# A change to a kernel

A Trainium2 kernel in raw Bass for eight cores. Each change is traced through the code before it is run; then its result is given, and at the end why.

## The reference

~~~python
import jax, jax.numpy as jnp
from jax import lax
import numpy as np
D_MODEL = 2048
BATCH = 16
SEQ = 2048
DEPTH = 2
D_MIX = D_MODEL
GROUP_DIM = 128
N_GROUPS = D_MIX // GROUP_DIM
MLA_WIDTH = D_MIX // 2
V_HEAD_DIM = 128
MLA_HEADS = MLA_WIDTH // V_HEAD_DIM
QK_NOPE_DIM = 128
QK_ROPE_DIM = 64
Q_LORA_RANK = 512
KV_LORA_RANK = 512
ROPE_THETA = 10000.0
Q_BLOCK = 128
CONF_WIDTH = D_MIX // 4
CONF_KERNEL = 31
SC_WIDTH = D_MIX - MLA_WIDTH - CONF_WIDTH
SC_KERNEL = 3
D_FF = 256 * ((8 * D_MODEL // 3 + 255) // 256)
IN_WIDTH = Q_LORA_RANK + KV_LORA_RANK + QK_ROPE_DIM + 2 * CONF_WIDTH + 3 * SC_WIDTH
RMS_EPS = 1e-6
LN_EPS = 1e-5
kernel_name = "hymba_mla_conformer_shortconv_macaron"
def rms_norm(x, g):
    xf = x.astype(jnp.float32)
    y = xf * lax.rsqrt(jnp.mean(xf * xf, axis=-1, keepdims=True) + RMS_EPS)
    return (y * g.astype(jnp.float32)).astype(x.dtype)
def layer_norm(x, g, b):
    xf = x.astype(jnp.float32)
    mu = jnp.mean(xf, axis=-1, keepdims=True)
    d = xf - mu
    var = jnp.mean(d * d, axis=-1, keepdims=True)
    return (d * lax.rsqrt(var + LN_EPS) * g.astype(jnp.float32) + b.astype(jnp.float32)).astype(x.dtype)
def swiglu(x, w_gate, w_up, w_down):
    return (jax.nn.silu(x @ w_gate) * (x @ w_up)) @ w_down
def causal_depthwise_conv(x, w):
    k, c = w.shape
    return lax.conv_general_dilated(
        x, w[:, None, :], window_strides=(1,), padding=[(k - 1, 0)],
        dimension_numbers=("NWC", "WIO", "NWC"), feature_group_count=c)
def rope_tables(seq):
    inv = 1.0 / (ROPE_THETA ** (jnp.arange(0, QK_ROPE_DIM, 2, dtype=jnp.float32) / QK_ROPE_DIM))
    ang = jnp.arange(seq, dtype=jnp.float32)[:, None] * inv[None, :]
    return jnp.cos(ang), jnp.sin(ang)
def apply_rope(x, cos, sin):
    xf = x.astype(jnp.float32)
    half = xf.shape[-1] // 2
    x1, x2 = xf[..., :half], xf[..., half:]
    return jnp.concatenate([x1 * cos - x2 * sin, x2 * cos + x1 * sin], axis=-1).astype(x.dtype)
def mla(c_q, c_kv, k_rope, q_norm, w_uq, kv_norm, w_ukv, cos, sin):
    b, s, _ = c_q.shape
    q = (rms_norm(c_q, q_norm) @ w_uq).reshape(b, s, MLA_HEADS, QK_NOPE_DIM + QK_ROPE_DIM)
    q_nope = q[..., :QK_NOPE_DIM]
    q_rope = apply_rope(q[..., QK_NOPE_DIM:], cos[:, None, :], sin[:, None, :])
    k_rope = apply_rope(k_rope, cos, sin)
    kv = (rms_norm(c_kv, kv_norm) @ w_ukv).reshape(b, s, MLA_HEADS, QK_NOPE_DIM + V_HEAD_DIM)
    k_nope, v = kv[..., :QK_NOPE_DIM], kv[..., QK_NOPE_DIM:]
    scale = (QK_NOPE_DIM + QK_ROPE_DIM) ** -0.5
    outs = []
    for i in range(s // Q_BLOCK):
        q0, q1 = i * Q_BLOCK, (i + 1) * Q_BLOCK
        sc = (jnp.einsum("bqhd,bkhd->bhqk", q_nope[:, q0:q1], k_nope[:, :q1])
              + jnp.einsum("bqhr,bkr->bhqk", q_rope[:, q0:q1], k_rope[:, :q1]))
        sc = sc.astype(jnp.float32) * scale
        qpos = q0 + jnp.arange(Q_BLOCK)[:, None]
        kpos = jnp.arange(q1)[None, :]
        sc = jnp.where(kpos <= qpos, sc, -jnp.inf)
        p = jax.nn.softmax(sc, axis=-1).astype(v.dtype)
        outs.append(jnp.einsum("bhqk,bkhd->bqhd", p, v[:, :q1]))
    o = jnp.concatenate(outs, axis=1)
    return o.reshape(b, s, MLA_HEADS * V_HEAD_DIM)
def conformer_conv(a, g, dw_w, dw_b, ln_g, ln_b):
    u = a * jax.nn.sigmoid(g)
    u = causal_depthwise_conv(u, dw_w) + dw_b
    u = layer_norm(u, ln_g, ln_b)
    return jax.nn.silu(u)
def short_conv(b_gate, c_gate, xs, w):
    return b_gate * causal_depthwise_conv(c_gate * xs, w)
def setup_inputs(seed: int = 0) -> dict:
    key = jax.random.key(seed)
    ks = jax.random.split(key, 24)
    f32 = jnp.float32
    L = DEPTH
    def w(k, shape, fan_in):
        return jax.random.normal(k, shape, f32) * (fan_in ** -0.5)
    def gain(k, shape):
        return 1.0 + 0.02 * jax.random.normal(k, shape, f32)
    def small(k, shape):
        return 0.02 * jax.random.normal(k, shape, f32)
    return {
        "x": jax.random.normal(ks[0], (BATCH, SEQ, D_MODEL), f32),
        "ffn1_norm": gain(ks[1], (L, D_MODEL)),
        "ffn1_w_gate": w(ks[2], (L, D_MODEL, D_FF), D_MODEL),
        "ffn1_w_up": w(ks[3], (L, D_MODEL, D_FF), D_MODEL),
        "ffn1_w_down": w(ks[4], (L, D_FF, D_MODEL), D_FF),
        "mix_norm": gain(ks[5], (L, D_MODEL)),
        "w_in": w(ks[6], (L, D_MODEL, IN_WIDTH), D_MODEL),
        "q_norm": gain(ks[7], (L, Q_LORA_RANK)),
        "w_uq": w(ks[8], (L, Q_LORA_RANK, MLA_HEADS * (QK_NOPE_DIM + QK_ROPE_DIM)), Q_LORA_RANK),
        "kv_norm": gain(ks[9], (L, KV_LORA_RANK)),
        "w_ukv": w(ks[10], (L, KV_LORA_RANK, MLA_HEADS * (QK_NOPE_DIM + V_HEAD_DIM)), KV_LORA_RANK),
        "conf_dw_w": w(ks[11], (L, CONF_KERNEL, CONF_WIDTH), CONF_KERNEL),
        "conf_dw_b": small(ks[12], (L, CONF_WIDTH)),
        "conf_ln_g": gain(ks[13], (L, CONF_WIDTH)),
        "conf_ln_b": small(ks[14], (L, CONF_WIDTH)),
        "sc_w": w(ks[15], (L, SC_KERNEL, SC_WIDTH), SC_KERNEL),
        "mix_out_norm": gain(ks[16], (L, N_GROUPS, GROUP_DIM)),
        "w_o": w(ks[17], (L, D_MIX, D_MODEL), D_MIX),
        "ffn2_norm": gain(ks[18], (L, D_MODEL)),
        "ffn2_w_gate": w(ks[19], (L, D_MODEL, D_FF), D_MODEL),
        "ffn2_w_up": w(ks[20], (L, D_MODEL, D_FF), D_MODEL),
        "ffn2_w_down": w(ks[21], (L, D_FF, D_MODEL), D_FF),
        "final_norm": gain(ks[22], (D_MODEL,)),
    }
def reference(x, ffn1_norm, ffn1_w_gate, ffn1_w_up, ffn1_w_down, mix_norm, w_in,
              q_norm, w_uq, kv_norm, w_ukv, conf_dw_w, conf_dw_b, conf_ln_g, conf_ln_b,
              sc_w, mix_out_norm, w_o, ffn2_norm, ffn2_w_gate, ffn2_w_up, ffn2_w_down,
              final_norm):
    b, s, _ = x.shape
    cos, sin = rope_tables(s)
    widths = [Q_LORA_RANK, KV_LORA_RANK, QK_ROPE_DIM, CONF_WIDTH, CONF_WIDTH, SC_WIDTH, SC_WIDTH, SC_WIDTH]
    split_at = [int(v) for v in np.cumsum(widths)[:-1]]
    h = x
    for l in range(DEPTH):
        h = h + 0.5 * swiglu(rms_norm(h, ffn1_norm[l]), ffn1_w_gate[l], ffn1_w_up[l], ffn1_w_down[l])
        z = rms_norm(h, mix_norm[l]) @ w_in[l]
        c_q, c_kv, k_rope, conf_a, conf_g, sc_b, sc_c, sc_x = jnp.split(z, split_at, axis=-1)
        o_mla = mla(c_q, c_kv, k_rope, q_norm[l], w_uq[l], kv_norm[l], w_ukv[l], cos, sin)
        o_conf = conformer_conv(conf_a, conf_g, conf_dw_w[l], conf_dw_b[l], conf_ln_g[l], conf_ln_b[l])
        o_sc = short_conv(sc_b, sc_c, sc_x, sc_w[l])
        y = jnp.concatenate([o_mla, o_conf, o_sc], axis=-1).reshape(b, s, N_GROUPS, GROUP_DIM)
        y = rms_norm(y, mix_out_norm[l]).reshape(b, s, D_MIX)
        h = h + y @ w_o[l]
        h = h + 0.5 * swiglu(rms_norm(h, ffn2_norm[l]), ffn2_w_gate[l], ffn2_w_up[l], ffn2_w_down[l])
    return rms_norm(h, final_norm)
~~~

## The kernel

This version passes the check below. Parts that the changes do not touch are left out, as marked.

~~~python
import numpy as np
from contextlib import ExitStack
import concourse.bass as bass
import concourse.mybir as mybir
from concourse.bass_utils import run_bass_kernel_spmd
F32 = mybir.dt.float32
BF16 = mybir.dt.bfloat16
ALU = mybir.AluOpType
AF = mybir.ActivationFunctionType
D = 2048
KC = 16
DFF = 5632
FC = 44
NPART = 4
FPP = 11
T = 512
H = 8
NS = 6
NH = 5
NHO = 2
RMS_EPS = 1e-6
# ... lines 22 to 28 stand in the diff
    'win': (29, 2048), 'uq': (8, 1024), 'ukv': (8, 1024), 'wo': (16, 2048),
    'g2': (44, 2048), 'u2': (44, 2048), 'd2': (64, 1408),
}
CAST_N = 4
class Sched:
# ... lines 34 to 42 left out
        self.res = {}
# ... lines 44 to 58 left out
    def _wait(self, eng, stamp):
        sem, key, val, peng = stamp
        if peng == eng:
            if eng == 'pe':
                return
        if val <= 0 or self.seen[eng].get(key, 0) >= val:
            return
        self.h[eng].wait_ge(sem, val)
        self.nwait += 1
        self.seen[eng][key] = val
    def _deps(self, eng, reads, writes):
        need = {}
        def add(stamp):
            k = stamp[1]
            if k not in need or need[k][2] < stamp[2]:
                need[k] = stamp
# ... lines 75 to 85 left out
        for s in need.values():
            self._wait(eng, s)
# ... lines 88 to 96 left out
    def _stamp(self, eng):
        return (self.sem[eng], self.semkey[eng], self.cnt[eng], eng)
    def op(self, eng, name, kw, reads=(), writes=()):
# ... lines 100 to 105 left out
    def mm(self, groups, reads=(), writes=()):
        self._deps('pe', reads, writes)
        ins = None
        for out, pairs, start, stop in groups:
            n = len(pairs)
            for i, (l, r) in enumerate(pairs):
                ins = self.nc.tensor.matmul(out, l, r, start=(start and i == 0), stop=(stop and i == n - 1))
                self.ninst += 1
        self.cnt['pe'] += 1
        ins.then_inc(self.sem['pe'], 1)
        self._commit(self._stamp('pe'), 'pe', reads, writes)
    def dma(self, q, out, in_, reads=(), writes=(), semname='d', serialize=True, commit=True):
        ds = self.dsem.get(semname)
        if ds is None:
            ds = [self._newsem(semname), 0]
            self.dsem[semname] = ds
        if serialize and ds[1] > 0:
            self._wait(q, (ds[0], semname, ds[1], 'dma'))
# ... lines 124 to 128 left out
        stamp = (ds[0], semname, ds[1], 'dma')
        if commit:
            self._commit(stamp, 'dma:' + semname, reads, writes)
        return stamp
    def wait_all_dma(self, eng):
        for name, ds in self.dsem.items():
            if ds[1] > 0:
                self._wait(eng, (ds[0], name, ds[1], 'dma'))
class Step:
    __slots__ = ('loads', 'fn', 'w', 'rel')
    def __init__(self, fn, loads=(), w=0.0, rel=None):
        self.loads = list(loads)
# ... lines 141 to 146 stand in the diff
    out = []
    acc = 0.0
# ... lines 149 to 157 left out
def build(nL, nS, S):
    nc = bass.Bass("TRN2", target_bir_lowering=False, dynamic_dma_scratch_size=8192)
    NT = S // T
    NKB = S // 128
    NV = nS * NT
    NPAR = nL * NPL + 16
    xT = nc.dram_tensor("xT", [NV * KC * 128, T], F32, kind="ExternalInput").ap()
    outT = nc.dram_tensor("outT", [NV * KC * 128, T], F32, kind="ExternalOutput").ap()
    hd = {'x': xT, 'out': outT}
# ... lines 167 to 173 stand in the diff
    wsrc, wdst = {}, {}
    for k, (nsl, W) in KINDS.items():
        wsrc[k] = nc.dram_tensor("w_" + k, [nL * nsl * 128, W], F32, kind="ExternalInput").ap()
        wdst[k] = nc.dram_tensor("b_" + k, [nL * nsl * 128, W], BF16, kind="Internal").ap()
    par_d = nc.dram_tensor("par", [128, NPAR], F32, kind="ExternalInput").ap()
    cst_d = nc.dram_tensor("cst", [128, S], F32, kind="ExternalInput").ap()
    msk_d = nc.dram_tensor("msk", [128, 128], F32, kind="ExternalInput").ap()
    dmat_d = nc.dram_tensor("dmat", [128, 128], F32, kind="ExternalInput").ap()
    with ExitStack() as stack:
        def sb(name, shape, dt):
# ... lines 184 to 190 stand in the diff
        ones = sb("ones", [128, 128], BF16)
        mask = sb("mask", [128, 128], BF16)
        dmat = sb("dmat_sb", [128, 128], F32)
        hin = sb("hin", [128, NH, T], F32)
        hout = sb("hout", [128, NHO, T], F32)
        accM = sb("accM", [128, T], F32)
        accS = sb("accS", [128, T], F32)
        sqt = sb("sqt", [128, 2, T], F32)
        lnt = sb("lnt", [128, T], F32)
        rsM = sb("rsM", [128, T], F32)
# ... lines 201 to 207 stand in the diff
        ubuf = sb("ubuf", [128, 4, T + 32], F32)
        uh = sb("uh", [128, 4, 32], F32)
        cacc = sb("cacc", [128, 4, T], F32)
        mbuf = sb("mbuf", [128, T + 4], F32)
# ... lines 212 to 218 stand in the diff
        krT = sb("krT", [128, S], BF16)
# ... lines 220 to 225 stand in the diff
        c32 = kvb[:, 0:4 * T].rearrange("p (a b) -> p a b", b=T)
        KVW = 4 * HS
# ... lines 228 to 231 left out
        def vkeys(i, a, b):
            return ovl((2 * i + 1) * HS + a // 2, (2 * i + 1) * HS + b // 2)
# ... lines 234 to 239 stand in the diff
            v = rot.get(name, 0)
            rot[name] = v + 1
            return v % n
# ... lines 243 to 249 left out
        def act(out, in_, func, reads, writes, **kw):
            sch.op('act', 'activation', dict(out=out, in_=in_, func=func, **kw), reads, writes)
        def tt(out, in0, in1, op, reads, writes, eng='dve'):
            sch.op(eng, 'tensor_tensor', dict(out=out, in0=in0, in1=in1, op=op), reads, writes)
        def stt(out, in0, scalar, in1, op0, op1, reads, writes):
            sch.op('dve', 'scalar_tensor_tensor',
                   dict(out=out, in0=in0, scalar=scalar, in1=in1, op0=op0, op1=op1), reads, writes)
# ... lines 257 to 260 left out
            sch.op('dve', 'tensor_scalar', kw, reads, writes)
# ... lines 262 to 267 stand in the diff
            nsl, W = KINDS[kind]
            si = nxt('slot', NS)
            r0 = (l * nsl + idx) * 128
# ... lines 271 to 306 stand in the diff
        def rstd_from(ps_ap, pkey, out_ap, okey, scale, eps):
            act(lnt[:, :], ps_ap, AF.Ln, [pkey], ['lnt'], scale=scale, bias=eps)
            act(out_ap, lnt[:, :], AF.Exp, ['lnt'], [okey], scale=-0.5)
        def fin2(bank, rs, rkey, i):
            sch.mm([(ps[:, bank, :], [(ones[:, :], smb[:, i, :])], True, True)],
# ... lines 312 to 321 stand in the diff
        class FFN:
            def __init__(self, which, l, s, t):
# ... lines 324 to 329 left out
                else:
# ... lines 331 to 336 stand in the diff
                if self.src == 'x':
                    for kc in range(KC):
                        st.append(Step(lambda i, kc=kc: sumsq(hin[:, i, :], ('hin', i), accP, 'accP', kc == 0),
                                       [('h', 'x', v, kc)]))
# ... lines 341 to 352 stand in the diff
                            [('hin', i), rk, 'par'], [('xnM', kc)])
# ... lines 354 to 360 left out
                    def g(sl, f=f, box=box):
                        b = bankM()
                        box['g'] = b
                        sch.mm([(ps[:, b, :], [(slots[:, sl, kc * 128:(kc + 1) * 128], xnM[:, kc, :])
                                               for kc in range(KC)], True, True)],
                               reads=[('slot', sl)] + xkM, writes=[('ps', b)])
                        gi = f % 2
                        act(sgt[:, gi, :], ps[:, b, :], AF.Tanh, [('ps', b)], [('sg', gi)], scale=0.5)
                        stt(sgt[:, gi, :], sgt[:, gi, :], 1.0, ps[:, b, :], ALU.add, ALU.mult,
                            [('ps', b), ('sg', gi)], [('sg', gi)])
                    def u(sl, f=f, box=box):
                        b = bankM()
                        sch.mm([(ps[:, b, :], [(slots[:, sl, kc * 128:(kc + 1) * 128], xnM[:, kc, :])
                                               for kc in range(KC)], True, True)],
                               reads=[('slot', sl)] + xkM, writes=[('ps', b)])
                        gi = f % 2
                        tt(actb[:, f, :], ps[:, b, :], sgt[:, gi, :], ALU.mult,
                           [('ps', b), ('sg', gi)], [('act', f)])
# ... lines 379 to 381 left out
            def dn(self):
                st = []
                gk, uk, dk = self.k
                for dc in range(KC):
                    box = {}
                    for q in range(NPART):
                        def d(sl, *hi, dc=dc, q=q, box=box):
# ... lines 389 to 391 left out
                            sch.mm([(ps[:, b, :], [(slots[:, sl, i * 128:(i + 1) * 128], actb[:, q * FPP + i, :])
                                                   for i in range(FPP)], q == 0, q == NPART - 1)],
                                   reads=[('slot', sl)] + [('act', q * FPP + i) for i in range(FPP)],
# ... lines 395 to 400 stand in the diff
                                sumsq(hout[:, o, :], ('hout', o), accM, 'accM', dc == 0)
                                hstore(self.dst, self.v, dc, o)
                        ld = [('w', dk, self.l, q * 16 + dc)]
# ... lines 404 to 407 left out
            def post(self):
# ... lines 409 to 415 stand in the diff
                    for kc in range(KC):
                        def f(i, kc=kc):
                            o = nxt('hout', NHO)
                            stt(hout[:, o, :], hin[:, i, :], pc(fcol + kc), rsP[:, :], ALU.mult, ALU.mult,
                                [('hin', i), 'rsP', 'par'], [('hout', o)])
# ... lines 421 to 429 stand in the diff
            sch.mm([(ps[:, 3, :], [(ones[:, :], sqb[:, i, :])], True, True)],
# ... lines 431 to 434 left out
        def mix_steps(l, s, t):
# ... lines 436 to 444 left out
            def add(fn, loads=(), n=0, rel=None):
                if n:
                    def g(*a):
                        fn(*a)
                        bg(n)
                    st.append(Step(g, loads, 0.0, rel))
# ... lines 451 to 457 stand in the diff
                    sch.op('dve', 'memset', dict(ap=mh[:, :, :], constant=0.0), [], [('mh', j) for j in range(4)])
            add(a0)
            for k2 in range(KC // 2):
                def f(i0, i1, k2=k2):
                    for i, kc in ((i0, 2 * k2), (i1, 2 * k2 + 1)):
                        stt(xnS[:, kc, :], hin[:, i, :], pc(base + 16 + kc), rsS[:, :], ALU.mult, ALU.mult,
                            [('hin', i), 'rsS', 'par'], [('xnS', kc)])
# ... lines 465 to 497 left out
                    def f(sl, j=j):
                        b = win(sl)
                        act(c32[:, j, :], ps[:, b, :], AF.Copy, [('ps', b)], ckeys(j))
                        act(lnb[:, j, :], ps[:, b, :], AF.Square, [('ps', b)], [('lnb', j)])
# ... lines 502 to 527 left out
            for j in range(4):
# ... lines 529 to 546 left out
                def fb(sl, j=j, box=box):
                    b = win(sl)
                    a2, a2k = box['a2']
                    tt(c32[:, j, :], ps[:, b, :], a2, ALU.mult, [('ps', b), a2k], ckeys(j))
# ... lines 551 to 560 stand in the diff
                    i = box['i']
                    sch.mm([(ps[:, 3, :], [(ones[:, :], sqb[:, i, :])], True, True)],
                           reads=[('sqb', i), 'ones'], writes=[('ps', 3)])
# ... lines 564 to 571 stand in the diff
            def proj(h):
                i = h % 2
                r0 = (par2 * H + h) * 128
# ... lines 575 to 584 stand in the diff
                    sch.mm([(ps[:, 3, :], [(slots[:, sl, kc * 256:kc * 256 + 128], cn[:, 0, kc, :]) for kc in range(4)],
# ... lines 586 to 593 left out
                def p2(sl):
                    box['s'] = sl
                    sch.mm([(ps[:, 3, :], [(slots[:, sl, kc * 256:kc * 256 + 128], cn[:, 1, kc, :]) for kc in range(4)],
# ... lines 597 to 603 stand in the diff
                    sch.mm([(ps[:, 3, tb * 128:(tb + 1) * 128],
                             [(cn[:, 1, kc, tb * 128:(tb + 1) * 128], slots[:, sl, kc * 256 + 128:kc * 256 + 256])
                              for kc in range(4)], True, True) for tb in range(4)],
# ... lines 607 to 613 stand in the diff
                add(p1, (), 2, rel=[lq])
# ... lines 615 to 637 left out
            def PV(ix):
# ... lines 639 to 643 left out
                sch.mm([(ps[:, 6, qlo:T], [(Vb[i][:, kb * 128:(kb + 1) * 128], P[:, pi, 0:N])], kb == 0, kb == NK - 1),
                        (ps[:, 7, qlo:T], [(ones[:, :], P[:, pi, 0:N])], kb == 0, kb == NK - 1)],
# ... lines 646 to 651 stand in the diff
            def ln_steps():
# ... lines 653 to 663 left out
                def c3():
# ... lines 665 to 671 left out
                    rstd_from(ta, tk, rsG, 'rsG', 1.0, LN_EPS)
# ... lines 673 to 680 stand in the diff
                        ts(cacc[:, j, :], cacc[:, j, :], pc(base + 184 + j), pc(base + 188 + j), ALU.mult, ALU.add,
# ... lines 682 to 684 left out
                        stt(cacc[:, j, :], ta, 1.0, cacc[:, j, :], ALU.add, ALU.mult, [tk, ('cacc', j)], [('cacc', j)])
# ... lines 686 to 695 stand in the diff
                box = {}
# ... lines 697 to 706 left out
                    group_norm_b(i, oa, ok, h, base + 204 + h)
# ... lines 708 to 716 stand in the diff
            for dc in range(KC):
                def fo(sl, i, dc=dc):
# ... lines 719 to 724 left out
                    hstore('b', v, dc, o)
# ... lines 726 to 732 stand in the diff
        sch.dma('pool', out=mask[:, :], in_=msk_d[:, :], writes=['mask'], semname='c1')
        sch.dma('pool', out=dmat[:, :], in_=dmat_d[:, :], writes=['dmat'], semname='c2')
        for l in range(nL):
            c0 = l * NPL + 56
            ts(par[:, c0:c0 + 124], par[:, c0:c0 + 124], 0.5, None, ALU.mult, None, ['par'], ['par'])
# ... lines 738 to 754 stand in the diff
            gu = F.gu()
# ... lines 756 to 759 left out
            dn = F.dn()
            pr = ffns[n + 1].prep() if n + 1 < len(ffns) else []
# ... lines 762 to 786 stand in the diff
                for i in range(n):
                    wready[(kind, l, i0 + i)] = st_
            return Step(f)
        def casts(kinds, l):
            ls = [[cast_step(k, l, i0) for i0 in range(0, KINDS[k][0], CAST_N)] for k in kinds]
            out = []
            for i in range(max(len(x) for x in ls)):
                for x in ls:
# ... lines 795 to 819 stand in the diff
            plan.append(s_)
            plan += after[i]
        seqW, seqH = [], []
        for si, s_ in enumerate(plan):
            for x in s_.loads:
                (seqW if x[0] == 'w' else seqH).append(x)
        st8 = dict(w=0, h=0, uw=0, uh=0)
        gotW, gotH = [], []
# ... lines 828 to 842 stand in the diff
                    assert iw < len(gotW), x
# ... lines 844 to 870 left out
def prep_shared(inp, nL, S):
# ... lines 872 to 890 left out
    NPAR = nL * NPL + 16
    par = np.zeros((128, NPAR), np.float32)
# ... lines 893 to 922 left out
def run(inputs, nL, n_cores, nS, S, core_ids=None, trace=False):
# ... lines 924 to 931 left out
        xs = x[c * nS:(c + 1) * nS]
# ... lines 933 to 936 left out
    res = run_bass_kernel_spmd(nc, in_maps, core_ids=(core_ids or list(range(n_cores))), trace=trace)
# ... lines 938 to 944 left out
    out, _ = run(inputs, nL=2, n_cores=8, nS=2, S=2048)
    return out
~~~

## The check

Each version is built for the chip and then run in the instruction-level simulator with its race detector on. The run must end, and the outputs must be finite and agree with the reference within bounds. A version can fail by a data race, a semaphore race, a deadlock, NaN or inf, wrong values, a read of memory that it has not written, or a refusal by the build. The simulator fills memory that was never written with NaN and refuses most reads of bytes that still belong to an earlier tile. The race detector takes semaphore waits and drains, with what follows from them, as order. Queue order serves between TensorE's matmuls and transposes, except in the row-tile case below; on another engine it does not order a compute instruction's write after an earlier compute instruction's read, whatever the distance. It also counts as data races, when nothing orders them, two engines on one PSUM bank and 32-partition quadrant, reads included; two matmuls from different row tiles of one tiling mode into one bank and quadrant; and two Pool instructions in which different Q7 cores both read or both write the same 16 partitions, the cores being counted from each operand's start partition. A wait on an engine's compute instruction covers its earlier compute instructions. Most reads of SBUF or PSUM bytes last written under another tensor's name are refused, padding included.

## Change 1, to the kernel above

~~~diff
--- before.py
+++ after.py
@@ -22,7 +22,7 @@
 LN_EPS = 1e-5
 SCALE = float(192 ** -0.5)
 NPL = 220
-LAG = 4
+LAG = 6
 MM = 0.216
 KINDS = {
     'g1': (44, 2048), 'u1': (44, 2048), 'd1': (64, 1408),
@@ -141,6 +141,15 @@
         self.fn = fn
         self.w = w
         self.rel = [x for x in self.loads if x[0] == 'w'] if rel is None else rel
+def bisect(xs, x):
+    lo, hi = 0, len(xs)
+    while lo < hi:
+        m = (lo + hi) // 2
+        if xs[m] <= x:
+            lo = m + 1
+        else:
+            hi = m
+    return max(0, lo - 2)
 def spread(base, extra, lo=0.0, hi=1.0):
     n = len(extra)
     tot = sum(s.w for s in base)
@@ -167,7 +176,7 @@
     for n in ('a', 'b', 'c'):
         hd[n] = nc.dram_tensor("h" + n, [NV * KC * 128, T], F32, kind="Internal").ap()
     rsd = {}
-    for n in ('a', 'c'):
+    for n in ('a', 'b', 'c'):
         rsd[n] = nc.dram_tensor("rs" + n, [NV * 128, T], F32, kind="Internal").ap()
     kscr = nc.dram_tensor("kscr", [2 * H * 128, S], BF16, kind="Internal").ap()
     vscr = nc.dram_tensor("vscr", [2 * H * 128, S], BF16, kind="Internal").ap()
@@ -184,7 +193,7 @@
             return stack.enter_context(nc.sbuf_tensor(name, shape, dt))
         xnM = sb("xnM", [128, KC, T], BF16)
         xnS = sb("xnS", [128, KC, T], BF16)
-        actb = sb("actb", [128, FC, T], BF16)
+        actf = sb("actf", [128, FC * T // 2], F32)
         sgt = sb("sgt", [128, 2, T], F32)
         slots = sb("slots", [128, NS, 2048], BF16)
         par = sb("par_sb", [128, NPAR], F32)
@@ -201,7 +210,6 @@
         rsS = sb("rsS", [128, T], F32)
         smb = sb("smb", [128, 3, T], BF16)
         accP = sb("accP", [128, T], F32)
-        rsW = sb("rsW", [128, T], F32)
         rsP = sb("rsP", [128, T], F32)
         rsGt = sb("rsG", [128, T], F32)
         cs = sb("cs_sb", [128, T], F32)
@@ -212,7 +220,7 @@
         mh = sb("mh", [128, 4, 2], F32)
         cn = sb("cn", [128, 2, 4, T], BF16)
         lnb = sb("lnb", [128, 4, T], BF16)
-        sqb = sb("sqb", [128, 2, T], BF16)
+        sqb = sb("sqb", [128, 3, T], BF16)
         qT = sb("qT", [128, 2, T], BF16)
         qrT = sb("qrT", [128, 2, T], BF16)
         kvb = sb("kvb", [128, 4 * S // 2], F32)
@@ -220,6 +228,7 @@
         P = sb("P", [128, 3, T], BF16)
         tmpt = sb("tmpt", [128, 4, T], F32)
         ps = stack.enter_context(nc.psum_tensor("ps", [128, 8, 512], F32))
+        actb = actf[:, :].bitcast(BF16).rearrange("p (f t) -> p f t", t=T)
         HS = S // 2
         Kb = [kvb[:, (2 * i) * HS:(2 * i + 1) * HS].bitcast(BF16) for i in range(2)]
         Vb = [kvb[:, (2 * i + 1) * HS:(2 * i + 2) * HS].bitcast(BF16) for i in range(2)]
@@ -234,6 +243,18 @@
         def ckeys(j):
             return ovl(j * T, (j + 1) * T)
         yT = xnS
+        big = [(kvb[:, i * T:(i + 1) * T], [('kv', 2 * i), ('kv', 2 * i + 1)]) for i in range(4 * HS // T)]
+        big += [(cacc[:, j, :], [('cacc', j)]) for j in range(4)]
+        big += [(tmpt[:, j, :], [('tmp', j)]) for j in range(4)]
+        big += [(ubuf[:, j, 0:T], [('ub', j)]) for j in range(4)]
+        act2 = []
+        for ap, ks in big:
+            hb = ap.bitcast(BF16)
+            act2.append((hb[:, 0:T], ks[0]))
+            act2.append((hb[:, T:2 * T], ks[-1]))
+        act2 += [(cn[:, a, j, :], ('cn', a, j)) for a in range(2) for j in range(4)]
+        act2 += [(krT[:, i * T:(i + 1) * T], ('kr', i)) for i in range(S // T)]
+        act2 += [(qT[:, i, :], ('q', i)) for i in range(2)] + [(qrT[:, i, :], ('qr', i)) for i in range(2)]
         sch = Sched(nc, stack)
         rot = {}
         def nxt(name, n):
@@ -262,6 +283,8 @@
         def pc(c):
             return par[:, c:c + 1]
         wready = {}
+        wbq = []
+        pes = []
         produced = set()
         staged = set()
         def wload(kind, l, idx):
@@ -271,36 +294,43 @@
             if (kind, l, idx) in staged:
                 sch.dma('pool', out=slots[:, si, 0:W], in_=wsrc[kind][r0:r0 + 128, :],
                         writes=[('slot', si)], semname="sslot%d" % si)
-                wready[(kind, l, idx)] = sch.dma(
-                    'sp', out=wdst[kind][r0:r0 + 128, :], in_=slots[:, si, 0:W],
-                    reads=[('slot', si)], semname="wb%d" % (si % 3))
                 staged.discard((kind, l, idx))
+                def wb():
+                    wready[(kind, l, idx)] = sch.dma(
+                        'sp', out=wdst[kind][r0:r0 + 128, :], in_=slots[:, si, 0:W],
+                        reads=[('slot', si)], semname="wb%d" % (si % 3))
+                wbq.append(wb)
+                if len(wbq) > 3:
+                    wbq.pop(0)()
             else:
+                while wbq:
+                    wbq.pop(0)()
                 sch._wait('sp', wready[(kind, l, idx)])
                 sch.dma('sp', out=slots[:, si, 0:W], in_=wdst[kind][r0:r0 + 128, :],
                         writes=[('slot', si)], semname="slot%d" % si)
             return si
         def wok(kind, l, idx):
-            return (kind, l, idx) in staged or (kind, l, idx) in wready
+            return (kind, l, idx) in staged or (kind, l, idx) in wready or len(wbq) > 0
         def hload(buf, v, kc):
             i = nxt('hin', NH)
             r0 = (v * KC + kc) * 128
-            sch.dma('sp', out=hin[:, i, :], in_=hd[buf][r0:r0 + 128, :],
+            sch.dma('pool', out=hin[:, i, :], in_=hd[buf][r0:r0 + 128, :],
                     reads=[('hd', buf, v, kc)], writes=[('hin', i)], semname="hin%d" % i)
             return i
         def hok(buf, v, kc):
             return buf == 'x' or (buf, v, kc) in produced
         def hstore(buf, v, kc, i):
             r0 = (v * KC + kc) * 128
-            sch.dma('sp', out=hd[buf][r0:r0 + 128, :], in_=hout[:, i, :],
+            sch.dma('pool', out=hd[buf][r0:r0 + 128, :], in_=hout[:, i, :],
                     reads=[('hout', i)], writes=[('hd', buf, v, kc)], semname="hout%d" % i)
             produced.add((buf, v, kc))
         def sumsq(src, skey, acc, akey, first):
+            sk = skey if isinstance(skey, list) else [skey]
             if first:
-                act(acc[:, :], src, AF.Square, [skey], [akey])
+                act(acc[:, :], src, AF.Square, sk, [akey])
             else:
                 i = nxt('sqt', 2)
-                act(sqt[:, i, :], src, AF.Square, [skey], [('sqt', i)])
+                act(sqt[:, i, :], src, AF.Square, sk, [('sqt', i)])
                 tt(acc[:, :], acc[:, :], sqt[:, i, :], ALU.add, [akey, ('sqt', i)], [akey])
         def fin1(acc, akey, i):
             act(smb[:, i, :], acc[:, :], AF.Copy, [akey], [('smb', i)])
@@ -312,10 +342,11 @@
                    reads=[('smb', i), 'ones'], writes=[('ps', bank)])
             rstd_from(ps[:, bank, :], ('ps', bank), rs[:, :], rkey, 1.0 / D, RMS_EPS)
         def rs_store(buf, v, rs, rkey):
-            sch.dma('sp', out=rsd[buf][v * 128:(v + 1) * 128, :], in_=rs[:, :],
+            sch.dma('pool', out=rsd[buf][v * 128:(v + 1) * 128, :], in_=rs[:, :],
                     reads=[rkey], writes=[('rsd', buf, v)], semname="rst_" + buf)
         def rs_load(buf, v, rs, rkey):
-            sch.dma('sp', out=rs[:, :], in_=rsd[buf][v * 128:(v + 1) * 128, :],
+            assert ('rsd', buf, v) in sch.res, (buf, v)
+            sch.dma('pool', out=rs[:, :], in_=rsd[buf][v * 128:(v + 1) * 128, :],
                     reads=[('rsd', buf, v)], writes=[rkey], semname="rld_" + str(rkey))
         xkM = [('xnM', kc) for kc in range(KC)]
         xkS = [('xnS', kc) for kc in range(KC)]
@@ -331,6 +362,7 @@
                     self.src, self.dst = 'b', 'c'
                 self.gcol = l * NPL + (0 if which == 1 else 32)
                 self.last = which == 2 and l == nL - 1
+                self.final = self.last and self.v == NV - 1
             def prep(self):
                 st = []
                 v = self.v
@@ -341,12 +373,10 @@
                     st.append(Step(lambda: fin1(accP, 'accP', 0)))
                     st.append(Step(lambda: None))
                     st.append(Step(lambda: fin2(bankM(), rsM, 'rsM', 0)))
-                elif self.src == 'c':
-                    st.append(Step(lambda: rs_load('c', v, rsM, 'rsM')))
+                else:
+                    st.append(Step(lambda: rs_load(self.src, v, rsM, 'rsM')))
                     st.append(Step(lambda: None))
-                else:
-                    st.append(Step(lambda: None))
-                rs, rk = (rsM, 'rsM') if self.which == 1 else (rsW, 'rsW')
+                rs, rk = rsM, 'rsM'
                 for kc in range(KC):
                     def f(i, kc=kc):
                         stt(xnM[:, kc, :], hin[:, i, :], pc(self.gcol + kc), rs[:, :], ALU.mult, ALU.mult,
@@ -395,6 +425,12 @@
                                    writes=[('ps', b)])
                             if q == NPART - 1:
                                 i = hi[0]
+                                if self.final:
+                                    ba, bk = big[dc]
+                                    stt(ba, ps[:, b, :], 0.25, hin[:, i, :], ALU.mult, ALU.add,
+                                        [('ps', b), ('hin', i)], bk)
+                                    sumsq(ba, bk, accM, 'accM', dc == 0)
+                                    return
                                 o = nxt('hout', NHO)
                                 stt(hout[:, o, :], ps[:, b, :], 0.25, hin[:, i, :], ALU.mult, ALU.add,
                                     [('ps', b), ('hin', i)], [('hout', o)])
@@ -409,7 +445,16 @@
                 st = [Step(lambda: fin1(accM, 'accM', 1))]
                 st.append(Step(lambda: None))
                 st.append(Step(lambda: fin2(bankM(), rsP, 'rsP', 1)))
-                if not self.last:
+                if self.final:
+                    fcol = nL * NPL
+                    for kc in range(KC):
+                        def f(kc=kc):
+                            ba, bk = big[kc]
+                            stt(ba, ba, pc(fcol + kc), rsP[:, :], ALU.mult, ALU.mult, bk + ['rsP', 'par'], bk)
+                            r0 = (self.v * KC + kc) * 128
+                            sch.dma('sp', out=outT[r0:r0 + 128, :], in_=ba, reads=bk, semname="fin%d" % (kc % 8))
+                        st.append(Step(f))
+                elif not self.last:
                     st.append(Step(lambda: rs_store(self.dst, self.v, rsP, 'rsP')))
                 else:
                     fcol = nL * NPL
@@ -421,9 +466,121 @@
                             hstore('out', self.v, kc, o)
                         st.append(Step(f, [('h', self.dst, self.v, kc)]))
                 return st
+        class Joint:
+            last = False
+            def __init__(self, l, va, vb, first):
+                self.l, self.v, self.first = l, (va, vb), first
+                self.gcol = l * NPL
+            def prep(self):
+                st = []
+                XN = ((xnM, 'xnM'), (xnS, 'xnS'))
+                for z in range(2):
+                    v = self.v[z]
+                    if self.first:
+                        def ld(z=z, v=v):
+                            for kc in range(KC):
+                                r0 = (v * KC + kc) * 128
+                                a, k = self.xbuf(z, kc)
+                                sch.dma('sp', out=a, in_=xT[r0:r0 + 128, :], writes=k, semname="x%d" % (kc % 8))
+                        st.append(Step(ld))
+                for z in range(2):
+                    v = self.v[z]
+                    for kc in range(KC):
+                        if self.first:
+                            def f(kc=kc, z=z):
+                                a, k = self.xbuf(z, kc)
+                                sumsq(a, k, accP, 'accP', kc == 0)
+                            st.append(Step(f))
+                        else:
+                            st.append(Step(lambda i, kc=kc: sumsq(hin[:, i, :], ('hin', i), accP, 'accP', kc == 0),
+                                           [('h', 'x', v, kc)]))
+                    st.append(Step(lambda: fin1(accP, 'accP', 0)))
+                    if not self.first:
+                        st.append(Step(lambda: None))
+                    st.append(Step(lambda: fin2(3, rsM, 'rsM', 0)))
+                    xn, xk = XN[z]
+                    for kc in range(KC):
+                        if self.first:
+                            def f(kc=kc, z=z, xn=xn, xk=xk):
+                                a, k = self.xbuf(z, kc)
+                                stt(xn[:, kc, :], a, pc(self.gcol + kc), rsM[:, :], ALU.mult, ALU.mult,
+                                    k + ['rsM', 'par'], [(xk, kc)])
+                            st.append(Step(f))
+                        else:
+                            def f(i, kc=kc, xn=xn, xk=xk):
+                                stt(xn[:, kc, :], hin[:, i, :], pc(self.gcol + kc), rsM[:, :], ALU.mult, ALU.mult,
+                                    [('hin', i), 'rsM', 'par'], [(xk, kc)])
+                            st.append(Step(f, [('h', 'x', v, kc)]))
+                return st
+            def xbuf(self, z, kc):
+                if z == 0:
+                    return actf[:, kc * T:(kc + 1) * T], [('act', 2 * kc), ('act', 2 * kc + 1)]
+                return big[kc]
+            def ab(self, z, f):
+                if z == 0:
+                    return actb[:, f, :], ('act', f)
+                return act2[f]
+            def gu(self):
+                st = []
+                XN = ((xnM, xkM), (xnS, xkS))
+                for f in range(FC):
+                    def g(sl, f=f):
+                        for z in range(2):
+                            xn, xk = XN[z]
+                            b = nxt('J', 8)
+                            sch.mm([(ps[:, b, :], [(slots[:, sl, kc * 128:(kc + 1) * 128], xn[:, kc, :])
+                                                   for kc in range(KC)], True, True)],
+                                   reads=[('slot', sl)] + xk, writes=[('ps', b)])
+                            act(sgt[:, z, :], ps[:, b, :], AF.Tanh, [('ps', b)], [('sg', z)], scale=0.5)
+                            stt(sgt[:, z, :], sgt[:, z, :], 1.0, ps[:, b, :], ALU.add, ALU.mult,
+                                [('ps', b), ('sg', z)], [('sg', z)])
+                    def u(sl, f=f):
+                        for z in range(2):
+                            xn, xk = XN[z]
+                            b = nxt('J', 8)
+                            sch.mm([(ps[:, b, :], [(slots[:, sl, kc * 128:(kc + 1) * 128], xn[:, kc, :])
+                                                   for kc in range(KC)], True, True)],
+                                   reads=[('slot', sl)] + xk, writes=[('ps', b)])
+                            a, k = self.ab(z, f)
+                            tt(a, ps[:, b, :], sgt[:, z, :], ALU.mult, [('ps', b), ('sg', z)], [k])
+                    st.append(Step(g, [('w', 'g1', self.l, f)], 32 * MM))
+                    st.append(Step(u, [('w', 'u1', self.l, f)], 32 * MM))
+                return st
+            def dn(self):
+                st = []
+                for dc in range(KC):
+                    bb = (4 + 2 * (dc % 2), 5 + 2 * (dc % 2))
+                    for q in range(NPART):
+                        def d(sl, *hi, dc=dc, q=q, bb=bb):
+                            for z in range(2):
+                                b = bb[z]
+                                ks = [self.ab(z, q * FPP + i) for i in range(FPP)]
+                                sch.mm([(ps[:, b, :], [(slots[:, sl, i * 128:(i + 1) * 128], ks[i][0])
+                                                       for i in range(FPP)], q == 0, q == NPART - 1)],
+                                       reads=[('slot', sl)] + [k for _, k in ks], writes=[('ps', b)])
+                                if q == NPART - 1:
+                                    i = hi[z]
+                                    o = nxt('hout', NHO)
+                                    stt(hout[:, o, :], ps[:, b, :], 0.25, hin[:, i, :], ALU.mult, ALU.add,
+                                        [('ps', b), ('hin', i)], [('hout', o)])
+                                    sumsq(hout[:, o, :], ('hout', o), (accM, accS)[z], ('accM', 'accS')[z], dc == 0)
+                                    hstore('a', self.v[z], dc, o)
+                        ld = [('w', 'd1', self.l, q * 16 + dc)]
+                        if q == NPART - 1:
+                            ld += [('h', 'x', self.v[0], dc), ('h', 'x', self.v[1], dc)]
+                        st.append(Step(d, ld, 2 * FPP * MM))
+                return st
+            def post(self):
+                st = []
+                for z in range(2):
+                    st.append(Step(lambda z=z: fin1((accM, accS)[z], ('accM', 'accS')[z], 1 + z)))
+                for z in range(2):
+                    st.append(Step(lambda z=z: fin2(3, rsP, 'rsP', 1 + z)))
+                    st.append(Step(lambda z=z: rs_store('a', self.v[z], rsP, 'rsP')))
+                return st
         rsG = rsGt[:, :]
         def group_norm_a(src, skey):
-            i = nxt('sqb', 2)
+            i = nxt('sqb', 3)
             act(sqb[:, i, :], src, AF.Square, [skey], [('sqb', i)])
             return i
         def group_norm_b(i, src, skey, yc, gcol, eps=RMS_EPS):
@@ -451,7 +608,7 @@
                 else:
                     st.append(Step(fn, loads, 0.0, rel))
             def a0():
-                sch.dma('sp', out=cs[:, :], in_=cst_d[:, g0:g0 + T], writes=['cs'], semname='tab')
+                sch.dma('pool', out=cs[:, :], in_=cst_d[:, g0:g0 + T], writes=['cs'], semname='tab')
                 rs_load('a', v, rsS, 'rsS')
                 if t == 0:
                     sch.op('dve', 'memset', dict(ap=uh[:, :, :], constant=0.0), [], [('uh', j) for j in range(4)])
@@ -551,10 +708,11 @@
                 add(fc, [('w', 'win', l, 17 + j)], 2)
                 add(fx, [('w', 'win', l, 21 + j)], 2)
                 add(fb, [('w', 'win', l, 25 + j)], 2)
+            gas, gbs = [], []
             for j in range(4):
                 box = {}
                 def ga(j=j, box=box):
-                    i = nxt('sqb', 2)
+                    i = nxt('sqb', 3)
                     act(sqb[:, i, :], c32[:, j, :], AF.Square, ckeys(j), [('sqb', i)])
                     box['i'] = i
                 def gb(j=j, box=box):
@@ -564,8 +722,10 @@
                     rstd_from(ps[:, 3, :], ('ps', 3), rsG, 'rsG', 1.0 / 128, RMS_EPS)
                     stt(yT[:, 12 + j, :], c32[:, j, :], pc(base + 204 + 12 + j), rsG, ALU.mult, ALU.mult,
                         ckeys(j) + ['rsG', 'par'], [('xnS', 12 + j)])
-                add(ga, (), 2)
-                add(gb, (), 2)
+                gas.append(ga)
+                gbs.append(gb)
+            for x in (gas[0], gas[1], gbs[0], gas[2], gbs[1], gas[3], gbs[2]):
+                add(x, (), 2)
             NK = 4 * t + 4
             cqk = [('cn', 0, kc) for kc in range(4)]
             ckk = [('cn', 1, kc) for kc in range(4)]
@@ -575,10 +735,10 @@
                 box = {}
                 def p0(sl):
                     if t > 0:
-                        sch.dma('sp', out=Kb[i][:, 0:g0], in_=kscr[r0:r0 + 128, 0:g0],
+                        sch.dma('pool', out=Kb[i][:, 0:g0], in_=kscr[r0:r0 + 128, 0:g0],
                                 reads=[('kd', par2, h, x) for x in range(t)], writes=kkeys(i, 0, g0),
                                 semname="kl%d" % i)
-                        sch.dma('sp', out=Vb[i][:, 0:g0], in_=vscr[r0:r0 + 128, 0:g0],
+                        sch.dma('pool', out=Vb[i][:, 0:g0], in_=vscr[r0:r0 + 128, 0:g0],
                                 reads=[('vd', par2, h, x) for x in range(t)], writes=vkeys(i, 0, g0),
                                 semname="vl%d" % i)
                     box['s'] = sl
@@ -597,7 +757,7 @@
                              True, True)], reads=[('slot', sl)] + ckk, writes=[('ps', 3)])
                     act(Kb[i][:, g0:g0 + T], ps[:, 3, :], AF.Copy, [('ps', 3)], kkeys(i, g0, g0 + T))
                     if t < NT - 1:
-                        sch.dma('sp', out=kscr[r0:r0 + 128, g0:g0 + T], in_=Kb[i][:, g0:g0 + T],
+                        sch.dma('pool', out=kscr[r0:r0 + 128, g0:g0 + T], in_=Kb[i][:, g0:g0 + T],
                                 reads=kkeys(i, g0, g0 + T), writes=[('kd', par2, h, t)], semname="ks%d" % i)
                 def p3():
                     sl = box['s']
@@ -607,7 +767,7 @@
                            reads=[('slot', sl)] + ckk, writes=[('ps', 3)])
                     act(Vb[i][:, g0:g0 + T], ps[:, 3, :], AF.Copy, [('ps', 3)], vkeys(i, g0, g0 + T))
                     if t < NT - 1:
-                        sch.dma('sp', out=vscr[r0:r0 + 128, g0:g0 + T], in_=Vb[i][:, g0:g0 + T],
+                        sch.dma('pool', out=vscr[r0:r0 + 128, g0:g0 + T], in_=Vb[i][:, g0:g0 + T],
                                 reads=vkeys(i, g0, g0 + T), writes=[('vd', par2, h, t)], semname="vs%d" % i)
                 lq, lkv = ('w', 'uq', l, h), ('w', 'ukv', l, h)
                 add(p0, [lq], 2, rel=[])
@@ -646,6 +806,7 @@
                        reads=[('p', pi), 'ones'] + vkeys(i, kb * 128, (kb + 1) * 128),
                        writes=[('ps', 6), ('ps', 7)])
             proj(0)
+            add(gbs[3], (), 2)
             proj(1)
             add(lambda: S_(0), (), 2)
             add(lambda: S_(1), (), 2)
@@ -673,8 +834,11 @@
                     for j in range(4):
                         tt(cacc[:, j, :], cacc[:, j, :], rsG, ALU.mult, [('cacc', j), 'rsG'], [('cacc', j)])
                 add(c0)
+                add(lambda: None)
                 add(c1)
+                add(lambda: None)
                 add(c3)
+                c4s, c5s = [], []
                 for j in range(4):
                     box = {}
                     def c4(j=j, box=box):
@@ -686,10 +850,15 @@
                         box['i'] = group_norm_a(cacc[:, j, :], ('cacc', j))
                     def c5(j=j, box=box):
                         group_norm_b(box['i'], cacc[:, j, :], ('cacc', j), 8 + j, base + 204 + 8 + j, 4.0 * RMS_EPS)
-                    add(c4)
-                    add(c5)
+                    c4s.append(c4)
+                    c5s.append(c5)
+                for x in (c4s[0], c4s[1], None, c5s[0], c4s[2], c5s[1], c4s[3], c5s[2], None, c5s[3]):
+                    add(x if x else (lambda: None))
+            late = []
             for ix in range(len(flat)):
                 h, kb = flat[ix]
+                if kb == 3 and late:
+                    add(late.pop(0), (), 2)
                 if kb < NK - 1:
                     add(lambda ix=ix: (PV(ix), S_(ix + 2)), (), 2)
                     continue
@@ -708,9 +877,13 @@
                 add(fl, (), 2)
                 if h + 2 < H:
                     proj(h + 2)
+                    add(fgn)
+                elif h < H - 1:
+                    late.append(fgn)
                 else:
                     add(lambda: None)
-                add(fgn)
+                    add(lambda: None)
+                    add(fgn)
                 if h == 4:
                     ln_steps()
             ykeys = xkS
@@ -726,7 +899,8 @@
                 add(fo, [('w', 'wo', l, dc), ('h', 'a', v, dc)])
             add(lambda: fin1(accS, 'accS', 2))
             add(lambda: None)
-            add(lambda: fin2(3, rsW, 'rsW', 2))
+            add(lambda: fin2(3, rsS, 'rsS', 2))
+            add(lambda: rs_store('b', v, rsS, 'rsS'))
             return st
         sch.op('dve', 'memset', dict(ap=ones[:, :], constant=1.0), [], ['ones'])
         sch.dma('pool', out=par[:, :], in_=par_d[:, :], writes=['par'], semname='c0')
@@ -738,17 +912,18 @@
         units = [(l, s, t) for l in range(nL) for s in range(nS) for t in range(NT)]
         N = len(units)
         lag = min(LAG, NV - 2)
-        order = [(1, u) for u in range(lag)]
+        npair = 2 if lag >= 4 else 1
+        order = [('J', p) for p in range(npair)] + [(1, u) for u in range(2 * npair, lag)]
         for u in range(N):
             if u + lag < N:
                 order.append((1, u + lag))
             order.append((2, u))
-        ffns = [FFN(w, *units[u]) for w, u in order]
+        ffns = [Joint(0, 2 * u, 2 * u + 1, u == 0) if w == 'J' else FFN(w, *units[u]) for w, u in order]
         for k in ('g1', 'u1', 'd1'):
             for idx in range(KINDS[k][0]):
                 staged.add((k, 0, idx))
         M = list(ffns[0].prep())
-        start, dns, end = {}, {}, {}
+        start, dns, end, prv = {}, {}, {}, {}
         post = []
         for n, F in enumerate(ffns):
             start[order[n]] = len(M)
@@ -762,25 +937,27 @@
             M += spread(dn, pr, 0.08, 0.92)
             end[order[n]] = len(M)
             post = F.post()
+            if n:
+                prv[order[n]] = order[n - 1]
         M += post
+        for p in range(npair):
+            for u in (2 * p, 2 * p + 1):
+                start[(1, u)], end[(1, u)] = start[('J', p)], end[('J', p)]
         cum = [0.0]
         for s_ in M:
             cum.append(cum[-1] + s_.w)
         after = [[] for _ in M]
-        def place(steps, lo, hi):
-            a, b = cum[lo], cum[hi]
+        def at(x):
+            return bisect(cum, x)
+        def place(steps, a, b):
             n = len(steps)
-            p = lo
             for j, s_ in enumerate(steps):
-                x = a + (b - a) * (j + 0.5) / n
-                while p < hi - 1 and cum[p + 1] < x:
-                    p += 1
-                after[p].append(s_)
+                after[min(len(M) - 1, at(a + (b - a) * (j + 0.5) / n))].append(s_)
         def cast_step(kind, l, i0):
             nsl, W = KINDS[kind]
             n = min(CAST_N, nsl - i0)
             def f():
-                sch._wait('pool', sch._stamp('pe'))
+                sch._wait('pool', pes[max(0, len(pes) - 14)])
                 r0 = (l * nsl + i0) * 128
                 st_ = sch.dma('pool', out=wdst[kind][r0:r0 + n * 128, :], in_=wsrc[kind][r0:r0 + n * 128, :],
                               semname="cast%d" % nxt('cast', 7), commit=False)
@@ -795,25 +972,31 @@
                     if i < len(x):
                         out.append(x[i])
             return out
-        wend = {}
-        wst = {}
+        UW = (2 * FC * KC + NPART * KC * FPP) * MM
+        a0 = cum[end[('J', npair - 1)]] + 30.0
+        z0 = cum[dns[(2, N - 2)]] - 4.0
+        lo = a0
+        wst, wnd = {}, {}
         for u in range(N):
-            prv = (1, u + lag) if u + lag < N else (2, u - 1)
-            wend[u] = dns[prv]
-            wst[u] = max(wend[u - 1] if u else dns[(1, lag - 1)], end[(1, u)] + 4)
+            lo = max(lo, cum[end[(1, u)]] + 30.0)
+            hi = min(a0 + (z0 - a0) * (u + 1) / N, cum[dns[prv[(2, u)]]] - 4.0)
+            wst[u], wnd[u] = lo, hi
+            assert hi - lo > 0.4 * UW, (u, lo, hi)
+            lo = hi
         mixk = lambda l: casts(('win',), l) + casts(('uq', 'ukv'), l) + casts(('wo',), l)
         f2k = lambda l: casts(('g2', 'u2'), l) + casts(('d2',), l)
-        place(mixk(0), end[(1, 0)], wst[0] if wst[0] > end[(1, 0)] + 40 else wst[0])
-        place(f2k(0), start[(1, min(2, lag - 1))], start[(2, 0)])
+        place(mixk(0), 0.2 * a0, 0.6 * a0)
+        place(f2k(0), 0.55 * a0, cum[start[(2, 0)]] - 0.5 * UW)
         for l in range(1, nL):
             u0 = l * NV
-            place(casts(('g1', 'u1'), l) + casts(('d1',), l), start[(2, u0 - NV)], start[(1, u0)] - 70)
-            place(mixk(l), start[(1, u0)] - 60, wst[u0] - 40)
-            place(f2k(l), start[(1, u0)], start[(2, u0)] - 40)
+            place(casts(('g1', 'u1'), l) + casts(('d1',), l), cum[start[(2, u0 - NV)]] - 0.7 * UW,
+                  cum[start[(1, u0)]] - 0.5 * UW)
+            place(mixk(l), cum[start[(1, u0)]] - 0.5 * UW, wst[u0] - 0.5 * UW)
+            place(f2k(l), cum[start[(1, u0)]], cum[start[(2, u0)]] - 0.5 * UW)
         for u in range(N):
-            place(mix_steps(*units[u]), wst[u], wend[u])
+            place(mix_steps(*units[u]), wst[u], wnd[u])
         plan = []
-        marks = set(v_ for k_, v_ in enumerate(sorted(start.values())) if k_ % 6 == 0)
+        marks = set(v_ for k_, v_ in enumerate(sorted(set(start.values()))) if k_ % 6 == 0)
         for i, s_ in enumerate(M):
             if i in marks:
                 plan.append(Step(sch.new_epoch))
@@ -828,15 +1011,16 @@
         pos = {id(x): n for n, x in enumerate(seqW)}
         freed = [False] * len(seqW)
         def pump():
+            while st8['h'] < len(seqH) and st8['h'] - st8['uh'] < NH and hok(*seqH[st8['h']][1:]):
+                gotH.append(hload(*seqH[st8['h']][1:]))
+                st8['h'] += 1
             while st8['w'] < len(seqW) and st8['w'] - st8['uw'] < NS and wok(*seqW[st8['w']][1:]):
                 gotW.append(wload(*seqW[st8['w']][1:]))
                 st8['w'] += 1
-            while st8['h'] < len(seqH) and st8['h'] - st8['uh'] < NH and hok(*seqH[st8['h']][1:]):
-                gotH.append(hload(*seqH[st8['h']][1:]))
-                st8['h'] += 1
         iw = ih = 0
         for s_ in plan:
             pump()
+            pes.append(sch._stamp('pe'))
             args = []
             for x in s_.loads:
                 if x[0] == 'w':
~~~

### Trace

1. Hunks in order.
- `LAG` goes 4 to 6; `bisect` is added; `rsd` gains 'b'; `actb` becomes a BF16 view of `actf`; `rsW` goes; `sqb` has 3 slots.
- `big` and `act2` reuse `kvb`, `cacc`, `tmpt`, `ubuf`, `cn`. `wload` defers write-backs through `wbq`. Activation-side DMAs (`hin`, `hout`, rs, tables, K/V) move from 'sp' to 'pool'.
- `rsM` serves both FFNs; `final` keeps the last tile in `big`. `Joint` runs two tiles per weight slot, with banks `nxt('J', 8)`, 4 to 7 and 3.
- The short-conv `ga`/`gb` steps are reordered, with `gbs[3]` after `proj(0)`. The conformer `c4`/`c5` steps are staggered. Some `fgn` are delayed through `late`.
- Placement moves to time windows; casts wait on `pes`; `pump` serves `h` first.

2. Space. `rsW` frees 2048 bytes per partition and the third `sqb` slot costs 1024. `actf` has 11264*4 = 45056 bytes, as `actb` had 44*512*2. The total falls.

3. Do the `act2` indices stay in range? HS = 1024, so `4 * HS // T` = 8 pieces of `kvb`, plus 4+4+4, gives 20 entries in `big`. `act2` gets 40 halves, then 8 `cn` pieces. FC = 44 uses f = 0..43, that is 40 halves and `cn[:, 0, 0..3]`. `krT`, `qT` and `qrT` are never reached, so any padding there survives. `xbuf` for z = 1 uses `big[0..15]`; for z = 0 the last piece ends at column 16*512 = 8192 of 11264.

4. Keys of those pieces. `cacc` and `cn` keys match printed uses. `ovl` is left out; the pair `('kv', 2 * i), ('kv', 2 * i + 1)` fits 256-column grains, and Kb's T columns of BF16 are 256 F32 columns. The `('ub', j)` and `('tmp', j)` uses are also unprinted, so nothing is settled against them.

5. Can the deferred write-back read an overwritten slot? Load k goes to slot k % 6. Load k+3 makes `len(wbq) > 3` and pops write-back k; load k+6 is emitted later, and its `writes=[('slot', si)]` then sees that read. At the first unstaged load, J1's `g1` 0, the queue is flushed, and `wready` for it was set long before. `wok` returning true on a non-empty queue could raise a missing key only for an uncast weight, but all loads before that point are staged ones.

6. Can the queues deadlock? Every wait names a stamp already emitted, and emission is one sequence, so a cycle needs a stamp ahead of itself. `pes[max(0, len(pes) - 14)]` is an older stamp. `new_epoch` is left out, though `sch.res` also carries stamps across it.

7. PSUM in `Joint`. In `gu` each group is complete within its step, and the banks rotate with `('ps', b)` keys. In `dn`, dc even uses 4 and 5, dc odd 6 and 7, open over q = 0..3. Inserted prep of the second `Joint` uses bank 3, so no open accumulation is cleared. For `post`, z = 0 uses `smb` 1 and z = 1 uses `smb` 2; the second `fin2` into `rsP` waits for the store's read of `rsP`.

8. Placement counts. NV = 8, lag = 6, npair = 2; the order is J0, J1, (1,4), (1,5), (1,6), (2,0), and so on. UW is (1408 + 704)*0.216 = 456. z0 - a0 is about 12100, over 16 units 756 each, above 0.4*UW = 182. For u = 0 the other bound, `dns[(1,6)]`, lies about 1180 after a0. For u = 15, lo is about 11370 against end[(1,15)] near 9600. The assert holds. The `rs_load` assert for 'b' also holds: mix steps end 4 before `dns[prv]`, and prep sits inside that dn.

9. Reordered short conv. Live `sqb` slots: ga0, ga1, gb0, ga2, gb1, ga3, gb2; at most two are live, so three slots suffice, and slot `i` of ga3 stays untouched up to gb3. But what of the other operand of gb3? It still runs `stt(yT[:, 12 + j, :], c32[:, j, :], ...)` with j = 3, and now comes after the whole of `proj(0)`.

10. Addresses. `c32 = kvb[:, 0:4 * T]`, so `c32[:, 3, :]` is `kvb` columns 1536 to 2047. `Vb[0]` is `kvb[:, HS:2 * HS]`, columns 1024 to 2047, viewed as BF16. Its BF16 columns 1024 to 2047 are therefore exactly `c32[:, 3, :]`. `proj(0)` has i = 0.
- t = 0: V goes to BF16 columns 0..511, F32 1024..1279, which is c32[2], already consumed by gb2. No damage.
- t = 1: p0 and p3 reach F32 1535. No damage.
- t = 2, g0 = 1024: p3 `act(Vb[i][:, g0:g0 + T], ...)` covers F32 1536..1791, the first half of c32[3], before gb3 reads it (the adds of p2 and p3 are in left-out lines, inside `proj`).
- t = 3, g0 = 1536: p0, whose `add(p0, [lq], ...)` is printed, loads `Vb[i][:, 0:g0]`, F32 1024..1791, and p3 fills 1792..2047. All of c32[3] is gone.

11. Does the key tracking save it? The trackers order accesses by emission: the V writes wait for ga3's read, and gb3 waits for the V writes. So nothing is unordered and no race is raised; gb3 just reads V. The bytes belong to the one tensor `kvb` and are written, so no stale-tile refusal follows. Two finite BF16 values read as one F32 give a finite number close to the odd element. Output group 15 thus becomes V scaled by an unrelated `rsG`, for half the tokens of t = 2 and all of t = 3, in both layers. That is one group in 16 of `y` feeding `w_o`, an error far above BF16 rounding.

12. Remaining places. `late` pops `fgn` at kb == 3 of the next head; whether `oa` survives depends on left-out lines. `c4`/`c5` keep at most two `sqb` slots pending. In the final tile, `big[0..15]` is written after the last mix has ended, and the `fin` DMAs read under `bk`. No earlier stop shows here.

13. Weighing. The build-time asserts and the synchronisation hold as far as printed. The certain fault is gb3 placed behind `proj(0)`, which overwrites `c32[:, 3, :]` at t = 2 and 3 on every schedule. The run is expected to end with finite outputs that disagree with the reference.

Verdict before the run: it gives wrong values (chance of passing: 6 in 100).

### Result

The version gave wrong values.

~~~text
output 0 (16, 2048, 2048): relative error 2.056e-01 (under 2e-2 is asked for); farthest at (0, 1133, 1369): 0.7800161838531494 for -1.283796787261963
~~~

## Trying a fix

Steps 9 to 11 found this fault. The message's farthest element is token 1133 of batch entry 0, so t = 2, column 109: inside the half of `c32[:, 3, :]` that `p3` of `proj(0)` fills with V before `gbs[3]` reads it. The relative error 2.056e-01 is theirs.

~~~diff
--- before.py
+++ after.py
@@ -725,5 +725,5 @@
                 gas.append(ga)
                 gbs.append(gb)
-            for x in (gas[0], gas[1], gbs[0], gas[2], gbs[1], gas[3], gbs[2]):
+            for x in (gas[0], gas[1], gbs[0], gas[2], gbs[1], gas[3], gbs[2], gbs[3]):
                 add(x, (), 2)
             NK = 4 * t + 4
@@ -807,5 +807,4 @@
                        writes=[('ps', 6), ('ps', 7)])
             proj(0)
-            add(gbs[3], (), 2)
             proj(1)
             add(lambda: S_(0), (), 2)
~~~

All four `gb` steps now read `c32` before `proj(0)` can load or write V there, and `gbs[2]` still stands between `gas[3]` and `gbs[3]`. The number of steps and of background calls is unchanged, and at most two `sqb` slots stay pending. No memory is added. What remains is a second value fault hidden by the first, in the delayed `fgn` or in left-out lines; the printed keys and buffers show none. Chance of passing: 90 in 100.

The patched version passed the check.

The run confirms the cause and shows no second fault in the check; the patched version was not run on a chip. The patch cures the fault: `gbs[3]` reads `c32[:, 3, :]` while it still holds its own data. It gives up only the delay behind `proj(0)`, so `gbs[3]` now directly follows `gbs[2]`. The printed code shows no other place to mend. The other hunks passed together, and none was tested alone.

## Why change 1 failed

The kernel's own code sets the rule: `c32 = kvb[:, 0:4 * T]` and `Vb[0]` are two views of one buffer, so every read of `c32` must be emitted before a projection writes the columns it shares. In the first kernel `add(ga, (), 2)` and `add(gb, (), 2)` stood together before any projection. A chip running the failing program order would compute the same wrong values (not run).

The trace in hindsight. The forecast before the first run was right. Step 10 decided it, with the columns of `c32[:, 3, :]` set against `Vb[0]`; step 11 ruled out a race and a refusal.

Recounted, these figures hold: 40 halves plus four `cn` pieces for 44, UW = 2112*0.216 = 456, about 12100/16 = 756, and two pending `sqb` slots.

Steps 4, 6, 10 and 12 leaned on left-out lines: `ovl`, `new_epoch`, the adds of `p2` and `p3`, and the source `oa`. The patched version keeps all of these with `Joint`, `late`, `wbq` and `big`, so its pass settles those doubts for the simulator only.

To carry over. When a step is delayed past other work in a kernel that overlays buffers, list every operand it still reads and work out in bytes, for the last loop trips too, whether the work now ahead of it writes the overlaid region; a dependency tracker that follows emission order will not object.
